# A change to a kernel

A Trainium2 kernel in Tile. Each change is traced through the code before it is run; then its result is given, and at the end why.

## The inputs

From the reference program:

~~~python
D_MODEL = 1024
BATCH = 1
SEQ = 512
DEPTH = 2
N_EVEN = (DEPTH + 1) // 2
N_ODD = DEPTH // 2
RMS_EPS = 1e-6
L2_EPS = 1e-6
D_FF = ((8 * D_MODEL + 3 * 256 - 1) // (3 * 256)) * 256
A_WIDTH = 256
A_CONV = 3
GDN_HEADS = 6
GDN_HEAD_DIM = 128
GDN_WIDTH = GDN_HEADS * GDN_HEAD_DIM
GDN_CONV = 4
GDN_CHUNK = 64
EV_SPLITS = (A_WIDTH, A_WIDTH, A_WIDTH, 3 * GDN_WIDTH, GDN_WIDTH, GDN_HEADS, GDN_HEADS)
EV_IN_COLS = sum(EV_SPLITS)
EV_MIX_WIDTH = A_WIDTH + GDN_WIDTH
RWKV_HEADS = 8
RWKV_HEAD_DIM = 64
RWKV_WIDTH = RWKV_HEADS * RWKV_HEAD_DIM
RWKV_W_LORA = 64
RWKV_A_LORA = 64
RWKV_V_LORA = 32
RWKV_G_LORA = 128
RWKV_LN_EPS = 64e-5
RWKV_SPLITS = (RWKV_WIDTH, RWKV_WIDTH, RWKV_WIDTH, RWKV_W_LORA, RWKV_A_LORA, RWKV_G_LORA)
RWKV_SHIFT_COLS = sum(RWKV_SPLITS)
MLA_HEADS = 8
MLA_NOPE = 64
MLA_ROPE = 32
MLA_V = 64
MLA_QK_DIM = MLA_NOPE + MLA_ROPE
MLA_Q_LORA = 512
MLA_KV_LORA = 256
MLA_WIDTH = MLA_HEADS * MLA_V
MLA_SPLITS = (MLA_Q_LORA, MLA_KV_LORA, MLA_ROPE)
~~~

The reference program's inputs, by name, type and shape:

~~~text
x: float32 [1, 512, 1024]
positions: int32 [1, 512]
norm_mix: float32 [2, 1024]
norm_ffn: float32 [2, 1024]
ffn_w_gu: float32 [2, 1024, 5632]
ffn_w_down: float32 [2, 2816, 1024]
ev_w_in: float32 [1, 1024, 3852]
ev_conv_a: float32 [1, 3, 256]
ev_conv_qkv: float32 [1, 4, 2304]
ev_a_log: float32 [1, 6]
ev_dt_bias: float32 [1, 6]
ev_out_norm: float32 [1, 128]
ev_w_out: float32 [1, 1024, 1024]
od_w_in: float32 [1, 1024, 2592]
od_shift_mu: float32 [1, 1792]
od_w0: float32 [1, 512]
od_w2: float32 [1, 64, 512]
od_a0: float32 [1, 512]
od_a2: float32 [1, 64, 512]
od_g2: float32 [1, 128, 512]
od_k_k: float32 [1, 512]
od_k_a: float32 [1, 512]
od_r_k: float32 [1, 8, 64]
od_lnx_w: float32 [1, 512]
od_lnx_b: float32 [1, 512]
od_vres_w1: float32 [0, 1024, 32]
od_vres_mu: float32 [0, 32]
od_vres_v0: float32 [0, 512]
od_vres_v2: float32 [0, 32, 512]
od_qa_norm: float32 [1, 512]
od_kva_norm: float32 [1, 256]
od_w_uq: float32 [1, 512, 768]
od_w_ukv: float32 [1, 256, 1024]
od_q_ln: float32 [1, 96]
od_k_ln: float32 [1, 96]
od_w_out: float32 [1, 1024, 1024]
~~~

## The kernel

This version passes the check below. Parts that the changes do not touch are left out, as marked.

~~~python
import bisect
import numpy as np
from contextlib import ExitStack
import concourse.bass as bass
import concourse.tile as tile
from concourse import mybir
F32 = mybir.dt.float32
F32R = mybir.dt.float32r
I32 = mybir.dt.int32
AF = mybir.ActivationFunctionType
OP = mybir.AluOpType
AX = mybir.AxisListType
PSUM = bass.MemoryType.PSUM
T = 512
D = 1024
KD = D // 128
# ... lines 17 to 20 left out
class Plan:
# ... lines 22 to 71 left out
    def when(self, ap, write=False, pe=False):
        name, p0, p1, f0, f1 = self.span(ap)
        t = self.base.get(name, 0.0)
        for u in self.uses.get(name, ()):
            if u[0] < p1 and p0 < u[1] and u[2] < f1 and f0 < u[3]:
                t = max(t, 0.0 if pe and u[6] else u[4], u[5] if write else 0.0)
        return t
    def note(self, outs, ins, t, pe=False):
# ... lines 80 to 82 left out
        for ap in ins:
            name, p0, p1, f0, f1 = self.span(ap)
            l = self.uses.setdefault(name, [])
            hit = False
            for u in l:
                if p0 <= u[0] and u[1] <= p1 and f0 <= u[2] and u[3] <= f1:
                    u[5] = max(u[5], t)
                    hit = hit or u[:4] == [p0, p1, f0, f1]
            if not hit:
                l.append([p0, p1, f0, f1, 0.0, t, False])
            self.last[name] = max(self.last.get(name, 0.0), t)
        for ap in outs:
            name, p0, p1, f0, f1 = self.span(ap)
            l = self.uses.setdefault(name, [])
            l[:] = [u for u in l if not (p0 <= u[0] and u[1] <= p1 and f0 <= u[2] and u[3] <= f1)]
            l.append([p0, p1, f0, f1, t, 0.0, pe])
# ... lines 99 to 114 left out
    def clear(self, ps, t):
        t = max(t, self.base.get(ps.tensor.name, 0.0), self.when(ps, True, True))
        for r0, r1, _ in sorted(self.turns(ps)[1]):
# ... lines 118 to 120 left out
    def place_op(self, e, cost, late, outs, ins):
        t = max([self.when(a) for a in ins] + [self.when(a, True) for a in outs])
        turns = [self.turns(a) for a in (*ins, *outs) if a.space == PSUM]
        while True:
            t, i = self.gap(e, t, cost)
            free = max([w[1] for d, _ in turns for w in d if w[0] <= t] +
                       [r[1] for _, d in turns for r in d if r[2] != e and r[0] < t + cost + late and r[1] > t], default=0.0)
# ... lines 128 to 142 left out
    def product(self, load, cost, out, ins, transpose=False):
        ready = max([self.when(out, True, True)] + [self.when(a) + 0.02 for a in ins])
        writes, reads = self.turns(out)
        at = max(ready, self.now)
        for r0, r1, _ in sorted(reads):
            if r0 < at + cost + 0.1 and r1 > at:
                at = ready = r1
        _, p0, p1, _, _ = self.span(out)
        cols = set(range(p0 // 32, (p1 + 31) // 32))
        alone = bool(cols & self.cols)
        if alone:
            start = max(self.now + 0.027 * (len(self.cols) > len(cols)), max(ready, self.started) + load)
            self.cols, self.now = cols, start + cost
        else:
            start = max(self.started + 0.01, max(ready, self.started) + load / 2)
# ... lines 158 to 210 left out
class Core:
# ... lines 212 to 214 left out
    def __init__(self, ctx, tc, I, O, first):
        self.ctx, self.tc, self.nc, self.I, self.O, self.first = ctx, tc, tc.nc, I, O, first
# ... lines 217 to 223 left out
        self.ps = self.pool(ctx, "ps", space=PSUM)
        self.pp, self.banks = None, {}
        self.V, self.A, self.G = (Engine(self, e, n) for e, n in ((self.nc.vector, "V"), (self.nc.scalar, "A"), (self.nc.gpsimd, "G")))
# ... lines 227 to 240 left out
    def nm(self, s):
        self.n += 1
        return f"{s}_{self.n}"
# ... lines 244 to 263 left out
    def dma(self, out, src):
        t = self.plan.op("D", max(0.46, int(np.prod(out.shape)) * 4 / 3.5e5), 2.0, [out], [src])
        self.emit(t, lambda: self.nc.sync.dma_start(out, src))
# ... lines 267 to 273 left out
    def const(self, name):
        return self.tile(self.con, list(self.I[name].shape), F32, "c_" + name)
    def big(self, dt=F32):
        return self.tile(self.mov, [128, KD, T], dt, "big", 4, typed=True)
# ... lines 278 to 280 left out
    def weight(self, src, kt, m):
        n = kt * m
        part = lambda dt=F32R: self.tile(self.low, [128, 512], dt, "w", 12, typed=True)
        out = []
        for a in range(0, n, 512):
            w = min(512, n - a)
            if isinstance(src, tuple):
                hi, lo = part(), part()
                for t, x in zip((hi, lo), src):
                    self.dma(t[:, :w].bitcast(F32), x[:, a:a + w])
            else:
                raw, hi, lo = part(F32), part(), part()
                self.dma(raw[:, :w], src[:, a:a + w])
# ... lines 294 to 345 left out
    def run(self, *streams):
# ... lines 347 to 349 left out
        while self.live:
# ... lines 351 to 372 left out
            w = next(e.gen, self)
# ... lines 374 to 378 left out
        if self.first:
            with self.tc.manual_schedule():
                for _, _, instr in sorted(self.ops, key=lambda o: o[:2]):
# ... lines 382 to 387 left out
    def do(self, stream):
        while True:
            try:
                next(stream)
# ... lines 392 to 423 left out
        return self.tile(pool, [128, T], F32, slot, n, self.nm(tag + "ps"))
# ... lines 425 to 434 left out
    def rel(self, tag="mm"):
        self.held[tag] -= 1
    def mm(self, ps, w, xs, first=True, last=True, late=False):
        n = len(xs)
        if late:
            for i, ((hi, lo), (xh, _)) in enumerate(zip(w, xs)):
# ... lines 441 to 443 left out
            for i, ((hi, _), (_, xl)) in enumerate(zip(w, xs)):
# ... lines 445 to 448 left out
        for i, ((hi, lo), (xh, xl)) in enumerate(zip(w, xs)):
# ... lines 450 to 454 left out
    def narrow(self, w, xs):
        ps = yield from self.take()
        n = sum(map(len, xs))
        i = 0
        for k, x in enumerate(xs):
# ... lines 460 to 463 left out
                i += 1
        return ps
    def project(self, src, xs, kt=KD, m=128, tag="mm", late=False):
        if self.live:
            yield from self.lock()
            w = self.weight(src, kt, m)
            ps = (yield from self.take(tag))[:m]
        else:
            ps = self.bank(tag)[:m]
            w = self.weight(src, kt, m)
        yield from self.mm(ps, w, xs, late=late)
        if self.live:
            self.flying -= 1
        return ps
    def lock(self):
        self.cur.eager = EAGER
        yield lambda: self.flying < self.sets
        self.cur.eager = False
        self.flying += 1
    def norm_begin(self, gain):
        self.gain = gain
        self.sqacc = self.tile(self.act, [128, T], F32, "sqacc")
        self.xh, self.xl = self.big(F32R), self.big(F32R)
        return [(self.xh[:, k], self.xl[:, k]) for k in range(KD)]
    def norm_add(self, k, x, dve=False):
        g = self.gain[:, k:k + 1]
        self.A.activation(self.xh[:, k], x, AF.Copy, scale=g)
        self.V.scalar_tensor_tensor(self.xl[:, k], x, g, self.xh[:, k], op0=OP.mult, op1=OP.subtract)
        sq = self.x2k() if k else self.sqacc
        if dve:
            self.V.tensor_tensor(sq, x, x, op=OP.mult)
        else:
            self.A.activation(sq, x, AF.Square)
        if k:
            self.G.tensor_tensor(self.sqacc, sq, self.sqacc, op=OP.add)
    def norm_sum(self, ps):
        for c in range(4):
            self.matmul(ps[:, c:c + 1], self.sqacc[:, c * 128:(c + 1) * 128], self.ones[:, :1], start=True, stop=True)
        self.norm_col(ps[:, 0:4])
    def norm_col(self, sums):
        self.col = col = self.tile(self.act, [128, 8], F32, "rscol", 2)
        self.V.tensor_scalar(col[:, 4:8], sums, 1.0 / D, EPS, op0=OP.mult, op1=OP.add)
        self.G.tensor_tensor(col[:, 0:4], col[:, 4:8], self.mhalf[:, 0:1].to_broadcast([128, 4]), op=OP.pow)
    def norm_end(self, tag):
        if self.live:
            yield self.sqacc
        ps = (yield from self.take(tag)) if self.live else self.bank(tag)
        self.norm_sum(ps)
        return (yield from self.norm_rows(ps, tag))
    def norm_rows(self, ps, tag):
        yield self.col
        for c in range(4):
            self.matmul(ps[:, c * 128:(c + 1) * 128], self.col[:, c:c + 1].to_broadcast([128, 128]), self.ident, start=True, stop=True)
        rs = self.tile(self.act, [128, T], F32, "rs")
        self.A.activation(rs, ps, AF.Copy)
        if self.live:
            self.rel(tag)
        return rs, self.col
    def ffn(self, fp, l, xs, xres, more, done):
        I, V, A = self.I, self.V, self.A
        half, ring = KF // 2, KD + 5
        hid = [[t[:, k] for k in range(KD)] for t in (self.big(F32R), self.big(F32R))]
        for part, t in zip(hid, more):
            part += [t[:, k] for k in range(ring - KD)]
        split = self.splits(fp) if l == 0 else iter(())
        for f0 in (0, half):
            hs = []
            for f in range(f0, f0 + half):
                pg = self.do(self.project(I["w_gu"][l, 2 * f], xs, tag="mf"))
                pu = self.do(self.project(I["w_gu"][l, 2 * f + 1], xs, tag="mf"))
                if f == 0:
                    rs, _ = self.do(self.norm_end("mm"))
                g, u, h = self.x2k(), self.x2k(), self.x2k()
                V.tensor_tensor(g, pg, rs[:], op=OP.mult)
                A.activation(g, g, AF.Silu)
                V.tensor_tensor(u, pu, rs[:], op=OP.mult)
                V.tensor_tensor(h, g, u, op=OP.mult)
                hi, lo = (part[f % ring] for part in hid)
                A.activation(hi, h, AF.Copy)
                V.tensor_tensor(lo, h, hi, op=OP.subtract)
# ... lines 544 to 550 stand in the diff
                    self.do(self.mm(ps, w, hs[a:b], first=a == 0, last=b == half))
                V.tensor_tensor(xres[:, c], ps, xres[:, c], op=OP.add)
                if f0:
                    done(c, xres[:, c])
    def even(self, gain, consts):
        tc, I, ident = self.tc, self.I, self.ident
        H, N, U = 6, 4, 24
        self.SLACK, self.plan.LEVEL = 0.52, 0.5
        self.plan.AHEAD = 0.5
        V, A, G, E, PE = self.V, self.A, self.G, self.E, self
        with ExitStack() as ctx:
            gp = self.pool(ctx, "gdn")
            self.phase(ctx, "gdn", mx=3, sc=4)
            take, rel = self.take, self.rel
            def tl(shape, tag, dt=F32, bufs=1):
                return self.tile(gp, [128] + shape, dt, tag, bufs)
            tmp = self.x2k
            def cst(name):
                src = I[name]
                consts[name] = t = tl(list(src.shape)[1:], name)
                return t
            cw, cwa, onorm = cst("conv_qkv"), cst("conv_a"), cst("out_norm")
            alog, dtb = cst("a_log"), cst("dt_bias")
            incl, negm = cst("incl"), cst("negm")
            c24 = lambda tag: tl([H, N], tag)
            beta, g, sp, gx = c24("beta"), c24("g"), c24("sp"), c24("gx")
            betaf, gf = (t.rearrange("p h n -> p (h n)") for t in (beta, g))
            gc, gl = tl([U], "gc"), tl([U], "gl")
            neg_eg, e_gl, e_kd = tl([U], "neg_eg"), tl([U], "e_gl"), tl([U], "e_kd")
            ssk, ssq = tl([U], "ssk"), tl([U], "ssq")
            R, rinv, r2b, br, brk = (tl([U], x) for x in ("R", "rinv", "r2b", "br", "brk"))
            kT, qT = tl([H, T], "kT"), tl([H, T], "qT")
            rv = tl([H, N, 128], "rv")
            L0, dm = tl([U, 128], "L0"), tl([U, 128], "dm")
            so = tl([H, N], "so")
            ssq3 = ssq.rearrange("p (h n) -> p h n", n=N)
            blk = lambda n: slice(n * 128, (n + 1) * 128)
            rs = oT = yh = yl = None
            zs, done = {}, set()
            ready = lambda *k: lambda: all(x in done for x in k)
            decays = ready(*(("d", h) for h in range(H)))
            x = self.big()
            xh, xl = self.big(F32R), self.big(F32R)
            xs = [(xh[:, k], xl[:, k]) for k in range(KD)]
            sqs = []
            self.fed = 0
            def feed():
                for k in range(KD):
                    self.dma(x[:, k], I["xT"][k])
                    yield None
                    self.copy(xh[:, k], x[:, k], gain[:, k:k + 1])
                    V.scalar_tensor_tensor(xl[:, k], x[:, k], gain[:, k:k + 1], xh[:, k], op0=OP.mult, op1=OP.subtract)
                    sqs.append(tmp())
                    self.square(sqs[k], x[:, k])
                    self.fed = k + 1
                    yield (lambda: self.flying > k // 4) if k in (1, 5) else None
                self.fed = KF
                for name, t in consts.items():
                    self.dma(t, I[name])
                G.tensor_scalar(cw, cw, 0.5, None, op0=OP.mult)
                done.add("fed")
            def norm():
                nonlocal rs
                p = yield from take("mx")
                for k in range(KD):
                    yield lambda: len(sqs) > k
                    yield sqs[k]
                    for n in range(N):
                        PE.matmul(p[32 * n:32 * n + 32, 0:128], self.ones[:, 0:32], sqs[k][:, blk(n)], start=k == 0, stop=k == KD - 1)
                yield ready("fed")
                self.copy(sqs[0][:, 0:128], p[:, 0:128])
                yield sqs[0][:, 0:128]
                PE.transpose(p[:, 128:256], sqs[0][:, 0:128], ident)
                self.norm_col(p[:, 128:256:32])
                rs, _ = yield from self.norm_rows(p, "mx")
                done.add("rs")
            def gates():
                wb = tmp()[:, 0:256]
                self.dma(wb, I["w_ba"])
                w3 = wb.rearrange("p (k c) -> p k c", c=32)
                V.tensor_tensor(w3, w3, gain[:, :, None].to_broadcast([128, KD, 32]), op=OP.mult)
                ps = yield from self.narrow(wb, [(x[:, k],) for k in range(KD)])
                done.add("ba")
                yield ready("rs")
# ... lines 635 to 665 left out
            def decay(h):
                yield ready("g")
# ... lines 668 to 678 left out
            def conv(j):
# ... lines 680 to 683 left out
                ps = yield from self.project(I["w_ev"][j], xs, tag=tag)
                yield ready("rs")
# ... lines 686 to 704 left out
            def keys(h):
# ... lines 706 to 711 left out
                yield ready(("d", h))
# ... lines 713 to 729 left out
            def inverses():
                nonlocal oT, yh
                yield ready(*(("k", h) for h in range(H)))
                yield from self.invert(L0)
                yield None
                oT, yh = self.big(), self.big(F32R)
# ... lines 736 to 766 left out
            def scan(h):
                yield ready("inv", ("v", h), ("q", h))
                S = None
                for n in range(N):
# ... lines 771 to 779 left out
                    if n < N - 1:
                        PE.transpose(p[:, 256:384], kT[:, h, blk(n)], ident)
                        kt = tl([128], "kt", bufs=8)
                        self.copy(kt, p[:, 256:384])
# ... lines 784 to 787 left out
                    if n < N - 1:
                        V.tensor_scalar(vk, p[:, 128:256], brk[:, u:u + 1], None, op0=OP.mult)
                        yield vk, self.clear(p)
                        PE.matmul(p[:, 256:384], kt, vk, start=True, stop=True)
# ... lines 792 to 807 left out
                yield ready(("z", h), *(("o", h, n) for n in range(N)))
                E.tensor_tensor(oT[:, h], oT[:, h], zs[h], op=OP.mult)
                split(h)
# ... lines 811 to 816 left out
            def split(k):
                self.copy(yh[:, k], oT[:, k])
                done.add(("y", k))
            def low():
                nonlocal yl
                yield ready("inv", *(("px", i) for i in range(H + 2)))
                yl = self.big(F32R)
                for k in (6, 7, 0, 1, 2, 3, 4, 5):
                    yield ready(("y", k))
                    E.tensor_tensor(yl[:, k], oT[:, k], yh[:, k], op=OP.subtract)
            def zgate(h):
                ps = yield from self.project(I["w_ev"][18 + h], xs)
# ... lines 829 to 832 left out
                if h >= 4:
                    yield ready(("y", h - 4))
# ... lines 835 to 837 left out
            def convs(j):
                t = []
                for i in (26, 28, 24):
                    ps = yield from self.project(I["w_ev"][i + j], xs)
# ... lines 842 to 854 left out
                split(H + j)
# ... lines 856 to 860 left out
            streams += [kinds[s[0]](int(s[1])) for s in "z0 z1 v0 q0 v1 q1 z2 z3 v2 q2 v3 q3 v4 q4 v5 q5 c0 c1 z4 z5".split()]
            self.run(*streams)
        return [(yh[:, k], yl[:, k]) for k in range(KD)]
    def invert(self, L):
        V, A, G, E, PE = self.V, self.A, self.G, self.E, self
        U = 24
        b1, b2 = self.big(), self.big()
        d, nt, x, tmp = (b1[:, 2 * i:2 * i + 2].rearrange("p k t -> p (k t)").rearrange("p (a b) -> p a b", b=32) for i in range(4))
# ... lines 869 to 943 left out
    def rope_tables(self):
        I, V, A = self.I, self.V, self.A
        pi = self.x2k(I32)
        pos = I["pos"]
        self.dma(pi, bass.AP(tensor=pos.tensor, offset=pos.offset, ap=[[0, 128], [1, T]]))
        invf = self.const("invf")
        self.dma(invf, I["invf"])
# ... lines 951 to 976 left out
    def invert64(self, L, mem):
        V, A, G, E, PE = self.V, self.A, self.G, self.E, self
        d, nt, x, tmp = (mem[:, 1024 * i:1024 * i + 1024].rearrange("p (a b) -> p a b", b=32) for i in range(4))
# ... lines 980 to 1036 left out
    def odd(self, xs, old, out):
        tc, I, ident = self.tc, self.I, self.ident
        V, A, G, E, PE = self.V, self.A, self.G, self.E, self
        CW = -0.5 * float(np.exp(np.float64(-0.5)))
        with ExitStack() as ctx:
# ... lines 1042 to 1045 left out
            w_od, w_uq, w_ukv, w_oo = (self.ahead[n] for n in ("w_od", "w_uq", "w_ukv", "w_oo"))
# ... lines 1047 to 1053 left out
            def cst(name, tag=None):
                return tl(list(I[name].shape)[1:], tag or name)
# ... lines 1056 to 1062 left out
            def constants():
                for t, n in ((mu, "od_mu"), (vec, "od_vec"), (lora, "lora"), (scan0, "scan0")):
                    self.dma(t, I[n])
                blocks = tmp()[:, 0:128]
                self.dma(sel32, I["sel"][:, 128:320])
                self.dma(blocks, I["sel"][:, 0:128])
# ... lines 1069 to 1082 left out
            ready = lambda *k: lambda: all(x in done for x in k)
# ... lines 1084 to 1087 left out
            def shifted(i, out, ps=None, tag="mm"):
                if ps is None:
                    ps = yield from self.project(w_od[i], xs, tag=tag)
                    yield ready("rs")
# ... lines 1092 to 1097 left out
            def head():
                nonlocal rs, rscol, maskg, t3
                ps = yield from self.project(w_od[0], xs)
                yield ready("const")
                rs, rscol = yield from self.norm_end("mx")
                yield None
                maskg, t3 = (self.tile(self.act, [128, 128], F32, "diag", 2) for _ in range(2))
                t3 = t3.rearrange("p (n c) -> p n c", c=32)
                self.dma(maskg, I["maskg"])
# ... lines 1107 to 1117 left out
            def lowrank(i0, nt, g0, dst, out):
                acc = tmp()
                for t in range(nt):
                    ps = yield from self.project(w_od[i0 + t], xs)
# ... lines 1122 to 1139 left out
            def kv_in():
                yield ready("rs", "rope")
                gk, gkn = cst("gk"), cst("gkn")
                gq.append(cst("gq"))
                for t, n in ((gk, "gk"), (gkn, "gkn"), (gq[0], "gq")):
                    self.dma(t, I[n])
# ... lines 1146 to 1151 left out
                self.dma(wk, I["w_kr"])
                ps = yield from self.narrow(wk, xs)
# ... lines 1154 to 1163 left out
                t1, t2 = (tmp()[:, 0:128].rearrange("p (n c) -> p n c", c=32) for _ in range(2))
# ... lines 1165 to 1176 left out
            def kv_up():
                yield ready("kv")
# ... lines 1179 to 1191 left out
                for n in range(4):
# ... lines 1193 to 1210 left out
                    def turn(khs, s, n):
                        for h0, kh in zip((0, 4), khs):
# ... lines 1213 to 1218 left out
                            self.dma(kd[h0:h0 + 4, :, s].rearrange("h d t -> d h t"), k[0:96].rearrange("p (h t) -> p h t", t=128))
# ... lines 1220 to 1222 left out
                yield ready("qp")
# ... lines 1224 to 1230 left out
            def q_in():
                yield lambda: gq
                yield ready(*(("r", j) for j in range(4)))
# ... lines 1234 to 1237 left out
            def q_up():
                yield ready(("c", 14))
                ropes, sqs = [], []
                pq = yield from take("po")
                def sums():
# ... lines 1243 to 1251 left out
                    yield ready("cq")
# ... lines 1253 to 1259 left out
                for t in range(6):
                    ps = yield from self.project(w_uq[t], cq, kt=4)
# ... lines 1262 to 1266 left out
                    if t < 4:
                        for i in range(2):
                            self.dma(qd[2 * t + i, 0:64], r[64 * i:64 * i + 64])
# ... lines 1270 to 1276 left out
                for i, op in ((0, OP.subtract), (1, OP.add)):
# ... lines 1278 to 1281 left out
                    self.dma(qd[:, 64 + 16 * i:80 + 16 * i], u1)
            half = (slice(0, 64), slice(64, 128))
            ar, bk, Es, Ws, ths, kfs = ({} for _ in range(6))
            vtok = tl([4, 2, 4, 64], "vtok")
            pcol = tl([8, 4], "pcol")
            def decay(j):
                yield ready("wa", *((("k", j - 2),) if j > 1 else ()))
# ... lines 1289 to 1308 left out
            def keys(j):
                ps = yield from self.project(w_od[2 + j], xs)
                yield ready("rs", ("w", j))
# ... lines 1312 to 1354 left out
            def rest(j):
                yield ready(("k", j))
# ... lines 1357 to 1361 left out
            def values(j):
                yield ready(("r", j))
# ... lines 1364 to 1375 left out
                self.dma(bvd[j], bv)
# ... lines 1377 to 1388 left out
            def products(j):
                yield ready(("b", j), ("r", j))
# ... lines 1391 to 1407 left out
            def inverse():
                yield ready(*(("l", j) for j in range(4)))
# ... lines 1410 to 1412 left out
                yh.append(self.big(F32R))
                yl.append(self.big(F32R))
                done.add("out")
            def chain():
                yield ready("inv", *(("v", j) for j in range(4)))
# ... lines 1418 to 1445 left out
                    E.tensor_tensor(y3, y3, st[:, 0:8, None].to_broadcast([128, 8, 64]), op=OP.subtract)
                    sq = tmp()
                    self.square(sq, yt)
                    V.tensor_reduce(st[:, 8:16], sq.rearrange("p (h d) -> p h d", d=64), axis=AX.X, op=OP.add)
                    V.tensor_scalar(st[:, 8:16], st[:, 8:16], 1.0 / 64, 64e-5, op0=OP.mult, op1=OP.add)
                    pow_(st[:, 8:16], [128, 8])
                    E.tensor_tensor(y3, y3, st[:, 8:16, None].to_broadcast([128, 8, 64]), op=OP.mult)
                    yield yt
                    pz = yield from take("pb")
                    for j in range(4):
                        PE.transpose(pz[:, blk(j)], yt[:, blk(j)], ident)
                    for j in range(4):
                        z = zs[j][:, 64 * n - 64:64 * n + 64]
                        for b, out, x in ((half[0], slice(0, 128), slice(0, 128)), (half[1], *half), (half[1], *half[::-1])):
                            self.affine(z[b, out], pz[b, blk(j)][:, x], lw_[b, j:j + 1], lb_[b, j:j + 1])
                    rel("pb")
                    done.add(("y", n))
                nxt = yield from ahead(0)
                for n in range(8):
                    H, Hn = Hs[n % 2], Hs[(n + 1) % 2]
                    bt, w = nxt
                    yield w, self.clear(pu)
                    for h, (j, i) in enumerate(heads):
                        PE.matmul(pu[half[1 - i], c64_(j)], Lh(j, i)[half[i], n, 0:64], w[half[i], i, c64_(j)], start=h < 2, stop=n == 0 and h > 5)
                    if n > 0:
                        yield H, self.clear(pu)
                        for h, (j, i) in enumerate(heads):
                            PE.matmul(pu[half[1 - i], c64_(j)], ar[j][half[i], n, 0], H[half[i], j], start=False, stop=h > 5)
                    V.tensor_copy(rhs, pu[:, 0:256])
                    if 0 < n < 7:
                        E.tensor_tensor(Hn, H, pcol[:, n, :, None].to_broadcast([128, 4, 64]), op=OP.mult)
                    yield rhs, self.clear(pu)
                    for j, i in heads:
                        PE.matmul(pu[half[1 - i], 256 + 64 * j:320 + 64 * j], Lh(j, i)[half[1 - i], n, 0:64], rhs[half[1 - i], c64_(j)], start=True, stop=True)
                    for i in range(2):
                        self.copy(w[half[1 - i], i], pu[half[1 - i], 256:512], -1.0)
                    if n < 7:
                        nxt = yield from ahead(n + 1)
                    if n < 7:
                        yield w, bt, self.clear(pq)
                        for j, i in heads:
                            PE.matmul(pq[half[i], c64_(j)], bt[:, 128 * j + 64 * i:128 * j + 64 * i + 64], w[:, i, c64_(j)], start=True, stop=True)
                        q = pq[:, 0:256].rearrange("p (j v) -> p j v", v=64)
                        if n == 0:
                            V.tensor_copy(Hn, q)
                        else:
                            V.tensor_tensor(Hn, Hn, q, op=OP.add)
                    yield w, self.clear(py)
                    o = (half[n % 2], half[1 - n % 2])
                    if n > 0:
                        for h, (j, i) in enumerate(heads):
                            PE.matmul(py[o[i], c64_(2 * j + i)], ar[j][half[i], n, 1], H[half[i], j], start=h < 2, stop=False)
                    for h, (j, i) in enumerate(heads):
                        PE.matmul(py[o[i], c64_(2 * j + i)], Lh(j, i)[:, n, 64:128], w[:, i, c64_(j)], start=n == 0 and h < 2, stop=h > 5)
                    if n % 2:
                        yt = tmp()
                        self.copy(yt, py)
                        self.spawn(group_norm(n, yt))
                for _ in range(3):
                    rel("p")
                self.banks.update(mx=2, po=2, p=0, qk=2)
                for j in range(4):
                    bv = tmp()
                    self.dma(bv, bvd[j])
                    yield ready("out", *(("y", n) for n in (1, 3, 5, 7)))
                    E.tensor_tensor(bv, bv, zs[j], op=OP.add)
                    pg = yield from take("mx")
                    PE.matmul(pg, g2[0][:, blk(j)], gd, start=True, stop=True)
                    V.tensor_tensor(bv, bv, pg, op=OP.mult)
                    rel("mx")
                    self.copy(yh[0][:, j], bv)
                    E.tensor_tensor(yl[0][:, j], bv, yh[0][:, j], op=OP.subtract)
                done.add("rec")
            def early():
                yield ready("rec")
                ys = [(yh[0][:, k], yl[0][:, k]) for k in range(4)]
                for c in range(KD):
                    x = tmp()
                    self.dma(x, old[c])
                    ps = yield from self.project(w_oo[c], ys, kt=4)
# ... lines 1526 to 1531 stand in the diff
                g2.append(cst("g2", "c1"))
                self.dma(g2[0], I["g2"])
            def ropes():
                yield ready(*(("w", j) for j in range(4)))
                yield from self.rope_turn()
                done.add("rope")
            yh, yl = [], []
            def attention():
                yield ready("q", "vt", *(("kh", n) for n in range(4)), *(("w", j) for j in range(4)))
                maska = cst("maska", "c0")
                self.dma(maska, I["maska"])
                flying = []
                def item(hp, n, qk, po):
                    s, w = blk(n), (n + 1) * 128
                    sms = []
                    for i in range(2):
                        yield qk[i]
                        p = yield from take("qk")
                        PE.matmul(p[:, 0:w], qk[i][0][0:96, s], qk[i][1][0:96, 0:w], start=True, stop=True)
                        h, sm = 2 * hp + i, self.x2k(full=True)
                        mx = sm[:, T:]
                        V.tensor_tensor_reduce(sm[:, 0:w], p[:, 0:w], maska[:, 384 - 128 * n:512], 1.0, -3e38, OP.add, OP.max, mx[:, 0:1])
                        rel("qk")
                        V.tensor_tensor(mx[:, 1:2], mx[:, 0:1], nrq[:, n, h:h + 1], op=OP.mult)
                        A.activation(sm[:, 0:w], sm[:, 0:w], AF.Exp, scale=rq[:, n, h:h + 1], bias=mx[:, 1:2], accum_out=mx[:, 2:3])
                        V.reciprocal(mx[:, 3:4], mx[:, 2:3])
                        if n < 3:
                            G.tensor_scalar(sm[:, w:w + 128], ident, mx[:, 3:4], None, op0=OP.mult)
                        else:
                            V.tensor_scalar(sm[:, 0:w], sm[:, 0:w], mx[:, 3:4], None, op0=OP.mult)
                        sms.append(sm)
                    for sm in sms:
                        yield sm
                        pt = yield from take("mx")
                        for m in range(n + 1):
                            if n < 3:
                                PE.matmul(pt[:, blk(m)], sm[:, blk(m)], sm[:, w:w + 128], start=True, stop=True)
                            else:
                                PE.transpose(pt[:, blk(m)], sm[:, blk(m)], ident)
                        self.copy(sm[:, 0:w], pt[:, 0:w])
                        rel("mx")
                    yield sms
                    for m in range(n + 1):
                        for i, b in enumerate(half):
                            h = 2 * hp + i
                            PE.matmul(po[b, s], vt[m][:, 64 * h:64 * h + 64], sms[i][:, blk(m)], start=m == 0, stop=m == n)
                    flying.pop()
                    left[hp] -= 1
                    last = left[hp] == 0
                    yield ready("out") if last else None
                    if last:
# ... lines 1583 to 1588 stand in the diff
                    qk = []
                    for h in (2 * hp, 2 * hp + 1):
                        yield None
                        qk.append((f(), f()))
                        self.dma(qk[-1][0][0:96], qd[h])
                        self.dma(qk[-1][1][0:96], kd[h])
                    for n in range(4):
                        yield lambda: len(flying) < 4
                        flying.append(0)
                        self.spawn(item(hp, n, qk, po))
# ... lines 1599 to 1605 stand in the diff
    r = np.arange(128)
    sel = np.zeros((128, 320), np.float32)
    sel[:, :128] = r[:, None] // 64 == r[None, :] // 64
    for t in range(6):
        sel[r, 128 + 32 * t + (2 * t + r // 64 if t < 4 else r // 16)] = 1
    incl = (r[:, None] <= r[None, :]).astype(np.float32)
    return {
        "ident": np.eye(128, dtype=np.float32),
        "ones": np.ones((128, 128), np.float32),
        "stack": np.tile(np.eye(32, dtype=np.float32), (4, 1)),
        "mhalf": np.full((128, 1), -0.5, np.float32),
        "incl": incl,
        "invf": np.tile((10000.0 ** (-np.arange(0, 32, 2, dtype=np.float32) / np.float32(32))).astype(np.float32), 8).reshape(128, 1),
        "sel": sel,
        "maskg": np.where(r[None, :] < 64, r[:, None] % 64 < r[None, :] % 64, r[:, None] % 64 <= r[None, :] % 64).astype(np.float32),
        "scan0": np.ascontiguousarray(np.broadcast_to((np.arange(T) % 64 != 0).astype(np.float32), (128, T))),
        "maska": np.concatenate([np.zeros((128, 384), np.float32), np.where(r[None, :] > r[:, None], -1e30, 0.0).astype(np.float32)], axis=1),
        "negm": np.where(incl > 0, 0.0, -1e30).astype(np.float32),
    }
def layout(i):
    c = np.ascontiguousarray
    rep = lambda a: c(np.broadcast_to(a, (128,) + a.shape))
    o = {}
    x = np.asarray(i["x"])
    o["xT"] = c(x[0].T.reshape(KD, 128, T))
    for n in ("norm_mix", "norm_ffn"):
        a = np.asarray(i[n])
        o[n] = c(a.reshape(2, KD, 128).transpose(2, 0, 1).reshape(128, 2 * KD))
    a = np.asarray(i["ffn_w_gu"])
    o["w_gu"] = c(a.reshape(2, KD, 128, 2, KF, 128).transpose(0, 4, 3, 2, 1, 5).reshape(2, 2 * KF, 128, KD * 128))
    a = np.asarray(i["ffn_w_down"])
    o["w_down"] = c(a.reshape(2, KF, 128, KD, 128).transpose(0, 3, 2, 1, 4).reshape(2, KD, 128, KF * 128))
    w = np.asarray(i["ev_w_in"])[0]
    ab, ac, ah, q, k, v, z, ba = np.split(w, [256, 512, 768, 1536, 2304, 3072, 3840], axis=1)
    o["w_ev"] = lay_cols(np.concatenate([k, q, v, z, ab, ac, ah], axis=1), 30)
    o["w_ba"] = c(np.pad(ba.reshape(KD, 128, 12), ((0, 0), (0, 0), (0, 20))).transpose(1, 0, 2).reshape(128, 256))
    a = np.asarray(i["ev_conv_qkv"])[0].reshape(4, 3, 6, 128)[:, [1, 0, 2]]
    o["conv_qkv"] = c(a.transpose(3, 1, 2, 0).reshape(128, 72))
    o["conv_a"] = c(np.asarray(i["ev_conv_a"])[0].reshape(3, 2, 128).transpose(2, 1, 0).reshape(128, 6))
    o["out_norm"] = c(np.asarray(i["ev_out_norm"])[0].reshape(128, 1))
    o["a_log"] = rep(np.asarray(i["ev_a_log"])[0])
    o["dt_bias"] = rep(np.asarray(i["ev_dt_bias"])[0])
    o["w_eo"] = lay_cols(np.concatenate([np.asarray(i["ev_w_out"])[0][256:], np.asarray(i["ev_w_out"])[0][:256]]), 8)
    w = np.asarray(i["od_w_in"])[0]
    mu = np.asarray(i["od_shift_mu"])[0]
    r_, k_, v_, wd, ad, gd, cq, ckv, kr = (slice(a, b) for a, b in zip((0, 512, 1024, 1536, 1600, 1664, 1792, 2304, 2560), (512, 1024, 1536, 1600, 1664, 1792, 2304, 2560, 2592)))
    cols = [wd, ad, gd, k_, r_, v_]
    o["w_od"] = lay_cols(np.concatenate([w[:, s] for s in cols + [cq, ckv]], axis=1), 20)
    o["w_kr"] = c(w[:, kr].reshape(KD, 128, 32).transpose(1, 0, 2).reshape(128, 256))
    o["od_mu"] = c(np.concatenate([mu[s] for s in cols]).reshape(14, 128).T)
    vec = [np.asarray(i["od_" + n])[0].reshape(512) for n in ("w0", "a0", "k_k", "k_a", "r_k", "lnx_w", "lnx_b")]
    o["od_vec"] = c(np.stack(vec).reshape(28, 128).T)
    o["lora"] = c(np.concatenate([np.asarray(i["od_w2"])[0], np.asarray(i["od_a2"])[0]]))
    o["g2"] = c(np.asarray(i["od_g2"])[0])
    qa, kva, ql, kl = (np.asarray(i["od_" + n])[0] for n in ("qa_norm", "kva_norm", "q_ln", "k_ln"))
    o["gq"] = c(np.concatenate([qa.reshape(4, 128), kva.reshape(2, 128), np.tile(ql[:64], 8).reshape(4, 128),
                                np.tile(ql[64:80], 8)[None], np.tile(ql[80:96], 8)[None]]).T)
    o["gkn"] = c(np.tile(kl[:64], 8).reshape(4, 128).T)
    o["gk"] = rep(kl[64:96])
    h = np.arange(8)[:, None] * 96
    perm = np.concatenate([(h + np.arange(a, b)[None]).reshape(-1) for a, b in ((0, 64), (64, 80), (80, 96))])
    u = np.asarray(i["od_w_uq"])[0][:, perm]
    o["w_uq"] = c(u.reshape(4, 128, 6, 128).transpose(2, 1, 0, 3).reshape(6, 128, 512))
    u = np.asarray(i["od_w_ukv"])[0].reshape(2, 128, 8, 2, 64)
    o["w_ukv"] = c(u.transpose(3, 1, 0, 2, 4).reshape(2, 128, 1024))
    u = np.asarray(i["od_w_out"])[0]
    o["w_oo"] = lay_cols(np.concatenate([u[512:], u[:512]]), 8)
    o["pos"] = c(np.asarray(i["positions"]).reshape(1, T))
    return o
def build(tc, I, O):
    program(tc, I, O, program(tc, I, O, None))
def program(tc, I, O, first):
    with ExitStack() as ctx:
        c = Core(ctx, tc, I, O, first)
# ... lines 1680 to 1686 stand in the diff
        def mixer_out(fp, l, w, ys, old):
            more = [c.tile(fp, [128, 5, T], F32R, "hid", 2) for _ in range(2)]
            xres = c.tile(fp, [128, KD, T], F32, "xres")
            xs = c.norm_begin(gf[:, KD * l:KD * l + KD])
            for k in range(KD):
                ps = c.do(c.project(w[k], ys, kt=len(ys), tag="mf", late=k < 2))
                x = c.tile(fp, [128, T], F32, "xold", 2)
                c.dma(x, old[k])
                c.V.tensor_tensor(xres[:, k], ps, x, op=OP.add)
                c.norm_add(k, xres[:, k])
            return xres, xs, more
        gm, c.ident, c.ones, c.mhalf, c.stack, gf = (c.const(n) for n in ("norm_mix", "ident", "ones", "mhalf", "stack", "norm_ffn"))
        c.dma(gm, I["norm_mix"])
        c.G.memset(c.ones, 1.0)
        c.A.activation(c.mhalf, c.ones[:, 0:1], AF.Copy, scale=-0.5)
        ys = c.even(gm[:, 0:KD], {"ident": c.ident, "stack": c.stack, "norm_ffn": gf})
        with ExitStack() as fx:
            fp = c.pool(fx, "ffn0")
            c.phase(fx, "ffn0", mf=6)
            xres, xs, more = mixer_out(fp, 0, I["w_eo"], ys, I["xT"])
            c.rope_tables()
            nxt = []
            def done(k, x):
                if k == 0:
                    nxt.append(c.norm_begin(gm[:, KD:2 * KD]))
                c.norm_add(k, x)
                c.dma(resid[k], x)
            c.ffn(fp, 0, xs, xres, more, done)
        xs = nxt[0]
        ys = c.odd(xs, resid, part)
# ... lines 1717 to 1723 stand in the diff
    import concourse.bacc as bacc
    from concourse.bass_utils import run_bass_kernel_spmd as _run
    arrays = {**layout(inputs), **shape_constants()}
    nc = bacc.Bacc("TRN2", target_bir_lowering=False, num_devices=1)
    I = {n: nc.dram_tensor("in_" + n, a.shape, mybir.dt.from_np(a.dtype), kind="ExternalInput").ap() for n, a in arrays.items()}
    O = {"outT": nc.dram_tensor("out_0", (KD, 128, T), F32, kind="ExternalOutput").ap()}
    with tile.TileContext(nc, schedule_with_timeline_sim=True) as tc:
        build(tc, I, O)
    r = _run(nc, [{"in_" + n: a for n, a in arrays.items()}], core_ids=[0])
    return np.ascontiguousarray(r.results[0]["out_0"].reshape(D, T).T)[None]
~~~

## The check

Each version is built for the chip and then run in the instruction-level simulator with its race detector on. The run must end, and the outputs must be finite and agree with the reference within bounds. A version can fail by a data race, a semaphore race, a deadlock, NaN or inf, wrong values, a read of memory that it has not written, or a refusal by the build. The simulator fills memory that was never written with NaN and refuses most reads of bytes that still belong to an earlier tile. Tile gives a tile its slot at its first write; tiles of one tag take their slots in the order in which the code first writes them, while other ready work may be reordered; a deadlock over slots is found when the kernel is built.

## Change 1, to the kernel above

~~~diff
--- before.py
+++ after.py
@@ -544,7 +544,8 @@
                 hs.append((hi, lo))
                 next(split, None)
             for c in range(KD):
-                next(split, None)
+                for _ in range(2 if f0 else 1):
+                    next(split, None)
                 ps = self.bank("mf")
                 for a, b in ((0, 8), (8, half)):
                     w = self.weight(I["w_down"][l, c][:, (f0 + a) * 128:(f0 + b) * 128], b - a, 128)
@@ -1526,6 +1527,15 @@
                     V.tensor_tensor(x, ps, x, op=OP.add)
                     rel()
                     self.dma(out[c], x)
+                yield ready(("att", 0), ("att", 1))
+                ys = [(yh[0][:, k], yl[0][:, k]) for k in (4, 5)]
+                for c in range(KD):
+                    x = tmp()
+                    self.dma(x, out[c])
+                    ps = yield from self.project(w_oo[KD + c], ys, kt=2)
+                    V.tensor_tensor(x, ps, x, op=OP.add)
+                    rel()
+                    self.dma(out[c], x)
             g2, zs = [], []
             def gate_weights():
                 yield ready(*(("w", j) for j in range(4)))
@@ -1583,6 +1593,7 @@
                         self.copy(yh[0][:, 4 + hp], po)
                         V.tensor_tensor(yl[0][:, 4 + hp], po, yh[0][:, 4 + hp], op=OP.subtract)
                         rel("po")
+                        done.add(("att", hp))
                 left = [4] * 4
                 for hp in range(4):
                     po = yield from take("po")
@@ -1599,7 +1610,7 @@
             self.run(constants(), chain(), inverse(), head(), *(products(j) for j in range(4)),
                      *(prep(j) for j in range(4)), *(values(j) for j in range(4)), gate_weights(), ropes(), kv_in(), q_in(), kv_up(), gd_in(), q_up(), attention(), early())
         self.sets = 2
-        return [(yh[0][:, k], yl[0][:, k]) for k in range(4, 8)]
+        return [(yh[0][:, k], yl[0][:, k]) for k in (6, 7)]
 def lay_cols(w, n):
     return np.ascontiguousarray(w.reshape(KD, 128, n, 128).transpose(2, 1, 0, 3).reshape(n, 128, KD * 128))
 def shape_constants():
@@ -1680,7 +1691,7 @@
         resid, part = (c.dr.tile([KD, 128, T], F32, name=n) for n in ("resid", "part"))
         c.ahead = {}
         for n, srcs in (("w_od", [I["w_od"][i] for i in range(20)]), ("w_ukv", [I["w_ukv"][i] for i in range(2)]),
-                        ("w_uq", [I["w_uq"][i] for i in range(6)]), ("w_oo", [I["w_oo"][i][:, 512:1024] for i in range(KD)])):
+                        ("w_uq", [I["w_uq"][i] for i in range(6)]), ("w_oo", [I["w_oo"][i][:, 512:1024] for i in range(KD)] + [I["w_oo"][i][:, 0:256] for i in range(KD)])):
             to = [tuple(c.dr.tile([128, x.shape[1]], F32, name=f"{n}{p}{i}") for p in "hl") for i, x in enumerate(srcs)]
             c.ahead[n] = to
             c.parts += zip(srcs, to)
@@ -1717,7 +1728,7 @@
         with ExitStack() as fx:
             fp = c.pool(fx, "ffn1")
             c.phase(fx, "ffn1", mf=6)
-            xres, xs, more = mixer_out(fp, 1, [I["w_oo"][k][:, 0:512] for k in range(KD)], ys, part)
+            xres, xs, more = mixer_out(fp, 1, [I["w_oo"][k][:, 256:512] for k in range(KD)], ys, part)
             c.ffn(fp, 1, xs, xres, more, lambda k, x: c.dma(O["outT"][k], x))
     return c
 def kernel(**inputs):
~~~

### Trace

1. The hunks in order.
 - `ffn`: two `next(split, None)` calls per `c` in the second half. This touches the splitting generator and the DRAM copies it writes.
 - `early`: a second loop over `c` that reads and rewrites `out[c]`. It touches `tmp` tiles, "w" tiles, "mm" banks, `w_oo[8..15]` and `yh`/`yl` blocks 4 and 5.
 - `item`: a new flag `("att", hp)`.
 - Return of `odd`: blocks 6 and 7 in place of 4 to 7.
 - `program`: eight more `w_oo` sources, `[:, 0:256]`, with DRAM pairs of [128, 256].
 - Second `mixer_out`: weight columns 256:512 in place of 0:512.

2. Do the weight columns and activations pair up? `o["w_oo"]` is `lay_cols` of `[u[512:], u[:512]]`, so within each 1024-wide row, block k at columns 128k belongs to row block k of that concatenation. Blocks 0 to 3 are `u[512:]` and blocks 4 to 7 are `u[:512]`. Before the change, `early` used 512:1024 with `yh` blocks 0 to 3, and `mixer_out` used 0:512 with `yh` blocks 4 to 7. So `yh` block 4+hp goes with weight block hp. The new loop uses `(4, 5)` with columns 0:256, which are weight blocks 0 and 1. `mixer_out` uses `(6, 7)` with 256:512, which are blocks 2 and 3. Each of the eight products is counted once.

3. Widths. In `early`, `kt=2, m=128` gives n = 256 and one pass with w = 256. `w_oo[KD + c]` for c = 0 and 7 gives indices 8 and 15 of a 16-entry list, each a tuple of [128, 256] tiles, so the tuple branch reads `x[:, 0:256]` in full. In `mixer_out`, `kt=len(ys)` is 2 and the source slice is 256 wide, so `raw[:, :256]` takes all of it. A part narrower than 512 already occurs: `w_down` with `b - a` = 3 has n = 384. The `mm` loops run over `zip(w, xs)` with two entries. With `late` and n = 2 the printed loop heads still enumerate every pair; their bodies are left out. The products remain split F32R operands of 128 rows into a 512-column bank, which is legal for one matmul.

4. Who writes the eight new DRAM pairs before the first read? They are appended at the end of `c.parts`, so the splitter must reach entry 44. Sources were 20 + 2 + 6 + 8 = 36 and become 44. `D_FF` is (8959 // 768) * 256 = 2816, hence KF = 22 and half = 11. Calls before: 2 * (11 + 8) = 38. Calls now: 11 + 8 + 11 + 16 = 46. The surplus was 2 and is 2 again, so a generator taking one step per part, with at most the same lead or drain, ends as before. The first new part is entry 37: after 30 calls up to the end of the second gate loop, calls 31 and 32 fall at c = 0, 37 and 38 at c = 3, and 45 and 46 at c = 7. The body of `splits` is left out, including its buffer width. The printed counts show no shortage, and 256 is narrower than every width it handled.

5. Two split steps back to back: could their buffers be overwritten early? The `ffn` body issues plain tiles, and Tile releases a slot only after all its accessors. Two consecutive steps can therefore cost waiting time, without exposing another tile's bytes in any printed line.

6. Is `dma(x, out[c])` ordered after the first `dma(out[c], x)`? The Trainium skill's DMA page warns that two DMAs through one queue are not ordered, and that the reader must wait for the first one's full semaphore. The queue `nc.sync` alone therefore proves nothing. Here `out` is `part`, made by `c.dr.tile([KD, 128, T], ...)`, so its accesses are those of a Tile tile and the dependency is given a semaphore. The emission order matters as well, since `sorted(self.ops, key=lambda o: o[:2])` orders by planned time. `dma` passes `[out], [src]` to the planner, and `when` takes u[4] of overlapping writes for the read, and u[5] of earlier reads for the write. For c = 0 the order is first write, then read, then second write. The same holds at c = 7. The later `c.dma(x, old[k])` in `mixer_out` is a further tracked read of `part`.

7. Are `yh` and `yl` blocks 4 and 5 written before use? `done.add(("att", hp))` follows both `self.copy(yh[0][:, 4 + hp], po)` and the `V.tensor_tensor(yl[0][:, 4 + hp], ...)`. The planned matmul time includes `when` of its inputs, so the sort keeps the writes first. `yh[0]` exists because the last item waits on "out", and `inverse` appends `yh` before adding that flag. `hp` is the parameter of `item`, so a later trip of the `hp` loop cannot change the flag's name.

8. Can the new wait close a cycle? `early` waits for attention 0 and 1. Attention waits on "q", "vt", "kh", "w" and "out", and none of the printed waits names a flag set by `early`. While it waits, `early` holds nothing: each trip ends with `rel()` and the store of `x`, and `flying` was lowered in `project`. `left[hp]` starts at 4 and drops once per item, so the fourth item sets the flag. That item issues its output matmuls before lowering `left`, so all four column blocks of `po` are issued when the last one copies.

9. Slots. In each new trip `x = tmp()` is first written at once by a load that depends only on the earlier `out[c]` store, so taking the slot does not depend on a later attention tile. `x` is then held through `project`, exactly one at a time, beside up to four flying items with two `sm` tiles each. Does the new overlap raise that peak? The first loop already has the same holding pattern beside attention, since `chain` sets `qk=2` before "rec" and both run from there. The depth of the `tmp` ring is left out. The number of simultaneously held tiles does not grow in the printed code. "w" needs two tiles per project, where a `kt=4` tuple also takes two, so its ring of 12 is no tighter.

10. PSUM. `project` takes "mm" and `rel()` returns it. Attention uses "qk", "mx" and "po", so the second loop does not compete with it for tagged banks. The V add reads one PSUM operand and one SBUF operand and writes SBUF, which is legal.

11. Numerics. The partial sum passes through DRAM in F32 as it did before, with one more rounding of an addition. Nothing there approaches a visible error.

12. Weighing. The riskiest accesses are the re-read of `out[c]`, closed by the tracked DRAM tile and the `[out], [src]` planning in `dma`, and the read of `w_oo[8..15]`, supported by 46 calls for 44 parts. The remaining doubt lies in the unseen splitter body and the `tmp` ring depth. No fault follows from the printed lines, so the forecast is that the version passes.

Verdict before the run: it passes the check (chance of passing: 83 in 100).

### Result

The version passed the check.

## Why change 1 passed

A near version produced NaN or inf:

~~~text
NonfiniteError: w_ooh10_2824 has 32768 nan elements, 100%
~~~

From that version to this one:

~~~diff
--- before.py
+++ after.py
@@ -545,5 +545,6 @@
                 next(split, None)
             for c in range(KD):
-                next(split, None)
+                for _ in range(2 if f0 else 1):
+                    next(split, None)
                 ps = self.bank("mf")
                 for a, b in ((0, 8), (8, half)):
~~~

The weak place is the supply of split weights. `next(split, None)` advances the splitter only in the layer-0 `ffn`, and the enlarged `c.parts` holds 20 + 2 + 6 + 16 = 44 sources.

With `for _ in range(2 if f0 else 1)` the calls are 11 + 8 + 11 + 16 = 46, so all 44 pairs are filled before `odd` reads them.

The near version keeps one call per `c`: 11 + 8 + 11 + 8 = 38. That was enough for the earlier 36 sources but not for 44. Counted from 0, the `w_oo` entries start at 28, so `w_oo[10]` is entry 38, the thirty-ninth.

With one part per call, 38 calls fill entries 0 to 37, and the first unfilled tile is the `h` half of `w_oo[10]`. The message names exactly that, `w_ooh10_2824`, and its 32768 elements are 128 × 256, all NaN. The body of `splits` is left out, but the index matches one part per call.

The deciding rule is a count in the code; that unwritten memory shows as NaN is the stated rule of the check.

The other new access, `self.dma(x, out[c])` after a store to the same tile, rests on Tile's tracked dependency on the DRAM tile.

On a chip. No chip run of this version is shown, and a pass in the simulator leaves that open.

The trace in hindsight. The forecast was right. Step 4 decided it: 46 calls for 44 parts, and the near version's 38 calls stop just before `w_oo[10]`. Step 4 rested on the left-out body of `splits`; the near version's message now supports one part per call. Step 3 leaned on the left-out `mm` bodies with two entries, step 9 on the unseen depth of the `tmp` ring, and step 10 on the unseen bank counts; the pass settles these for the simulator only. Step 4 counted the margin but did not state what one call per `c` would leave unwritten, which the near run shows.

To carry over. When a change adds items to a list that a generator fills as a side task, count the `next` calls in every loop that advances it against the new length, and check that the last item is filled before its first reader.
